# A change to a kernel

A Trainium2 kernel in raw Bass for eight cores. Each change is traced through the code before it is run; then its result is given, and at the end why.

## The inputs

From the reference program:

~~~python
D_MODEL = 1024
BATCH = 1
SEQ = 1024
DEPTH = 2
DEC_BATCH = 8
DEC_SEQ = 4
PAST_LEN = 4096
PAGE_SIZE = 128
D_CONV_A = D_MODEL // 2
D_CONV_B = D_MODEL // 2
CONV_A_WIDTH = 31
CONV_B_WIDTH = 3
N_HEADS = 8
Q_LORA = 384
KV_LORA = 256
QK_NOPE = 128
QK_ROPE = 64
V_DIM = 128
ROPE_THETA = 10000.0
SM_SCALE = (QK_NOPE + QK_ROPE) ** -0.5
Q_BLOCK = 128
D_FF = -(-8 * D_MODEL // (3 * 256)) * 256
N_CONV_LAYERS = (DEPTH + 1) // 2
N_MLA_LAYERS = DEPTH // 2
RMS_EPS = 1e-6
LN_EPS = 1e-5
kernel_name = "hybrid_conformer_shortconv_mla_decoder_step"
~~~

The reference program's inputs, by name, type and shape, before any split over the cores:

~~~text
x_prompt: float32 [1, 1024, 1024]
x_sample: float32 [8, 4, 1024]
state_conv_a: float32 [1, 8, 30, 512]
state_conv_b: float32 [1, 8, 2, 512]
cache_kv_latent: float32 [1, 320, 128, 256]
cache_k_rope: float32 [1, 320, 128, 64]
page_table: int32 [8, 32]
mix_pre_gain: float32 [2, 1024]
mix_post_gain: float32 [2, 1024]
ffn_pre_gain: float32 [2, 1024]
ffn_post_gain: float32 [2, 1024]
w_ffn_gate: float32 [2, 1024, 2816]
w_ffn_up: float32 [2, 1024, 2816]
w_ffn_down: float32 [2, 2816, 1024]
w_in_conv: float32 [1, 1024, 2560]
conv_a_w: float32 [1, 31, 512]
conv_a_b: float32 [1, 512]
ln_a_gain: float32 [1, 512]
ln_a_bias: float32 [1, 512]
conv_b_w: float32 [1, 3, 512]
w_out_conv: float32 [1, 1024, 1024]
w_in_mla: float32 [1, 1024, 704]
q_norm_gain: float32 [1, 384]
w_uq: float32 [1, 384, 1536]
kv_norm_gain: float32 [1, 256]
w_uk: float32 [1, 256, 8, 128]
w_uv: float32 [1, 256, 8, 128]
w_o_mla: float32 [1, 1024, 1024]
~~~

## The kernel

This version passes the check below. Parts that the changes do not touch are left out, as marked.

~~~python
from contextlib import ExitStack
import numpy as np
import concourse.bass as bass
from concourse import mybir
F32 = mybir.dt.float32
F32R = mybir.dt.float32r
I32 = mybir.dt.int32
U32 = mybir.dt.uint32
ALU = mybir.AluOpType
ACT = mybir.ActivationFunctionType
AX_X = mybir.AxisListType.X
CORES = 8
# ... lines 13 to 16 left out
SAMPLE = DEC_BATCH * DEC_SEQ
TOKENS = SEQ + SAMPLE
OWN = SEQ // CORES
OWN_TOKENS = OWN + SAMPLE
# ... lines 21 to 32 left out
HEADS = 8
Q_LORA, KV_LORA, ROPE, NOPE, VDIM = 384, 256, 64, 128, 128
QC, LC = Q_LORA // P, KV_LORA // P
# ... lines 36 to 243 left out
        eng.wait_ge(self.folded, sum(self.gains(i) is not None for i in range(self.first, n + 1)))
# ... lines 245 to 285 left out
def front_stage(nc, c, t):
    mix = c.acc
    with ExitStack() as ctx:
        sb = lambda n, s, d=F32: ctx.enter_context(nc.sbuf_tensor(n, s, d))
# ... lines 290 to 336 left out
        turned, kept = sem("plain_turned"), [sem(f"plain_kept{j}") for j in range(2)]
# ... lines 338 to 408 left out
        def _(pe):
# ... lines 410 to 414 left out
            def turn(i):
                wait_rows(pe, i)
                for half in range(2):
                    if i >= 2:
                        pe.wait_ge(kept[half], i - 1)
# ... lines 420 to 436 left out
            def turn_small():
                pe.wait_ge(kept[0], TILES)
# ... lines 439 to 446 left out
            def first_product(n, g, part=(0, DC)):
                stream.wait(pe, n)
                pe.wait_ge(operand_lo, TILES if g == GROUPS - 1 else -(-c.groups[g].stop // P))
                if g == 1:
                    pe.wait_ge(kept[n], QT)
# ... lines 452 to 492 left out
        def _(act):
# ... lines 494 to 562 left out
            def keep_rows(i):
                act.wait_ge(turned, 2 * i + 2)
                act.copy(c.y[:, 4:8, tile_columns(i)], plain_banks[i % 2][1].rearrange("p (k n) -> p k n", k=4)).then_inc(kept[1], 1)
# ... lines 566 to 649 left out
        def _(dve):
# ... lines 651 to 697 left out
            def keep_rows(i):
                dve.wait_ge(turned, 2 * i + 1 + (i == QT))
                if i == QT:
                    dve.tensor_copy(c.y[:, :, SEQ:TOKENS], plain_banks[i % 2][0][:, 0:DC * SAMPLE].rearrange("p (k n) -> p k n", k=DC)).then_inc(kept[0], 1)
                else:
                    dve.tensor_copy(c.y[:, 0:4, tile_columns(i)], plain_banks[i % 2][0].rearrange("p (k n) -> p k n", k=4)).then_inc(kept[0], 1)
            def norm_rows(i):
                at, p = tile_columns(i), tile_rows(i)
                dve.wait_ge(rstd_spread, i + 1)
                dve.wait_ge(kept[0], i + 1)
                if i < QT:
                    dve.wait_ge(kept[1], i + 1)
# ... lines 710 to 758 left out
def out_stage(nc, c, t):
# ... lines 760 to 765 left out
    with ExitStack() as ctx:
        sb = lambda n, s, d=F32: ctx.enter_context(nc.sbuf_tensor(n, s, d))
# ... lines 768 to 931 left out
class OwnQueries:
    PIECES = GROUPS + 1
    def __init__(self, nc, norm, c, own, stream, first, bank, space):
        sem = lambda n: nc.alloc_semaphore(f"own_{n}")
        self.norm, self.c, self.own, self.stream, self.first = norm, c, own, stream, first
        columns = lambda x: x.rearrange("p (k n) -> p k n", n=OWN_TOKENS)
        self.y = columns(space[:, 0:DC * OWN_TOKENS])
        self.bank = columns(bank[:, 0:QC * OWN_TOKENS])
        at, places = (LC + 1) * TOKENS, []
        for chunks in (QC, DC, 1):
            places.append(columns(c.acc[:].rearrange("p k n -> p (k n)")[:, at:at + chunks * OWN_TOKENS]))
            at += chunks * OWN_TOKENS
        own.acc, own.y_kept, self.rstd = places
        self.picked, self.done, self.root_picked = sem("tokens_picked"), sem("queries_done"), sem("inverse_roots_picked")
    def columns(self, g):
# ... lines 947 to 949 left out
        return pieces + [(slice(OWN, OWN_TOKENS), slice(SEQ - cols.start, TOKENS - cols.start))] * (cols.stop > SEQ)
# ... lines 951 to 969 left out
    def dve(self, dve):
        dve.wait_ge(self.done, 1)
        dve.wait_ge(self.root_picked, self.PIECES)
        dve.tensor_tensor(self.own.acc, self.bank, self.rstd.to_broadcast([P, QC, OWN_TOKENS]), ALU.mult)
# ... lines 974 to 992 left out
def ffn_stage(nc, c, own, t):
# ... lines 994 to 1012 left out
    with ExitStack() as ctx:
        sb = lambda n, s, d=F32: ctx.enter_context(nc.sbuf_tensor(n, s, d))
# ... lines 1015 to 1018 left out
        hidden = sb("hidden", [P, max(TOKENS, DC * OWN_TOKENS)])
# ... lines 1020 to 1614 left out
                for what in ("U2", "U3", "W", "C22", "C21"):
                    join(what, f)
                for part in ("S1", "S3"):
                    sum_weights(part, f + 1)
                if f > FIRST_UNIT:
                    multiply(f, LATE_GROUP)
                if f % 2:
                    sum_weights("S2", f + 1)
                    join("C11", f)
                    low(f, LATE_GROUP)
                    multiply(f, G0)
                    join("C12", f)
                    low(f, G0)
                    multiply(f, G1)
                    low(f, G1)
                    sum_weights("S4", f + 1)
                else:
                    join("C11", f)
                    join("C12", f)
                    multiply(f, G0)
                    for n in range(DC * G):
                        add((f // 2 - 1) * DC * G + n)
                        if f == FIRST_UNIT and n == 9:
                            late_again()
                        if n == 1:
                            multiply(f, G1)
                        if n == 3:
                            sum_weights("S2", f + 1)
                        if n == 7:
                            sum_weights("S4", f + 1)
                    for g in split_groups(f):
                        low(f, g)
            f = LAST_UNIT
            for what in ("U2", "U3", "W", "C22", "C21", "C12"):
                join(what, f)
            multiply(f, G1)
            join("C11", f)
            low(f, G1)
            multiply(f, G0)
            low(f, G0)
            multiply(f, LATE_GROUP)
            low(f, LATE_GROUP)
            for n in range(LAST_DOWN, len(down_tiles)):
                add(n)
                if n == LAST_DOWN + DC + 2:
                    key_norm.fold(dve, 0)
                if n == LAST_DOWN + DC + 4:
                    key_norm.scale(dve, 0)
                    dve.wait_ge(y_back[0], 16)
                    key_norm.share(dve, 0, 1)
                if n == len(down_tiles) - 4:
                    key_norm.fold(dve, 1)
                if n == len(down_tiles) - 2:
                    key_norm.share(dve, LATE, 1)
            key_norm.scale(dve, 1)
            key_norm.fold(dve, 2)
            dve.wait_ge(y_back[1], 16)
            key_norm.share(dve, 1, 1)
            key_norm.share(dve, LATE + 1, 1)
            key_norm.scale(dve, 2)
            dve.wait_ge(y_back[2], 16)
            key_norm.share(dve, 2, 1)
            key_norm.share(dve, LATE + 2, 1)
            for g in range(G):
                key_norm.fold(dve, LATE + g)
                key_norm.invert(dve, LATE + g)
                queries.pick_root(dve, key_norm.rstd, g)
                for n, (b, tile_group) in enumerate(key_tiles):
                    if tile_group == g:
                        dve.wait_ge(key_done, n + 1)
                        dve.tensor_tensor(c.acc[:, b, c.groups[g]], key_banks[n % len(key_banks)][:, 0:c.widths[g]],
                                                key_norm.rstd[:, 0:c.widths[g]], ALU.mult).then_inc(key_taken, 1)
            queries.dve(dve)
        c.w_hi, c.w_lo = hi_slots, lo_slots
def half_runs(t):
    return t["cache_kv_latent"].rearrange("l n (r s) d -> (l n r) (s d)", s=RUN // 2)
def mla_stage(nc, c, own, t, k):
    RING = 5
    PER = 4
    PAIRS = RUN // (2 * PER)
# ... lines 1695 to 1700 stand in the diff
        ps = lambda n, s: ctx.enter_context(nc.psum_tensor(n, s, F32))
        score = [ps(f"score{j}", [P, SEQ]) for j in range(2)]
        turn_bank, out_bank = [ps(f"turn_bank{j}", [P, 512]) for j in range(2)], [ps(f"attended{j}", [P, 512]) for j in range(2)]
        rot = [score[0][:, 0:512], score[0][:, 512:], score[1][:, 0:512]]
        ring = [score[1][:, 512:], turn_bank[0][:], turn_bank[1][:], out_bank[0][:], out_bank[1][:]]
        s_scores, s_probs = sb("s_scores", [P, KEYS + SAMPLE])[:], sb("s_probs", [P, KEYS + SAMPLE])[:]
        later = own.o_lat[:].rearrange("p l h n -> p (l h n)")
        cos, sin, by_cos, by_sin = later[:, 0:TOKENS], later[:, TOKENS:2 * TOKENS], s_probs, s_scores
        later = own.w_uv[:].rearrange("p l n -> p (l n)")
        squares = [later[:, 0:LC * GW], later[:, LC * GW:2 * LC * GW], sb("key_squares", [P, LC * GW])[:]]
        pages, offset, new_empty = sb("pages", [P, 1], I32), sb("run_offset", [P, 3]), sem("s_new_empty")
        primer = sb("exponential_primer", [P, 1])
        key_norms = [Norm(nc, ctx, c, f"keys{g}", [(g, "plain", c.acc, LC, ROW_KVN, k.latent)],
                          (squares[g], sb(f"key_rstd{g}", [P, GW])[:]), rot[g]) for g in range(GROUPS)]
        query_norm = Norm(nc, ctx, own, "queries", [(0, "plain", own.acc, QC, ROW_QN, own.acc)], None, ring[-1])
        raw, key_rows, swap = c.acc[:, LC, :], k.key_rows, k.swap
        index_landed, swap_landed, rope_consts, own_consts = sem("page_table_landed"), sem("swap_landed"), sem("rope_consts"), sem("own_rope_consts")
        ids_set = sem("run_ids_set")
        rotated, sin_set, cos_set, key_set, stored = sem("key_turned"), sem("key_by_sin_set"), sem("key_by_cos_set"), sem("key_set"), c.stored
        prob_rows, prob_turned = sb("prob_rows", [P, 2 * SEQ]), sb("prob_turned", [P, 2 * SEQ])
        q_by_cos, q_by_sin = sb("q_by_cos", [P, HEADS // 2, OWN_TOKENS]), sb("q_by_sin", [P, HEADS // 2, OWN_TOKENS])
        w_ukT = prob_rows[:].rearrange("p (h l) -> p h l", h=HEADS)
        q_nope = prob_turned[:, 0:HEADS * OWN_TOKENS].rearrange("p (h n) -> p h n", h=HEADS)
        q_raw = prob_turned[:, HEADS * OWN_TOKENS:HEADS * OWN_TOKENS * 3 // 2].rearrange("p (h n) -> p h n", h=HEADS // 2)
        by_head = k.w_uq.rearrange("p k (h n) -> p k h n", h=HEADS)
        w_pair, pairs_set = sb("w_uq_rope_pairs", [P, QC, HEADS // 2, P]), sem("rope_pairs_set")
        own_cos, own_sin = sb("own_cos", [P, OWN_TOKENS]), sb("own_sin", [P, OWN_TOKENS])
        done, kept = sem("query_done"), {"act": sem("query_kept_act"), "dve": sem("query_kept_dve")}
        q_cos_set, zeroed, rope_set, y_kept = sem("q_by_cos_set"), sem("q_rope_zeroed"), sem("q_rope_set"), sem("own_residual_kept")
        causal, front = sb("causal_sb", [P, P]), sb("front_sb", [P, CORES])
        prob = [prob_rows[:, j * SEQ:(j + 1) * SEQ] for j in range(2)]
        probT = [prob_turned[:, j * SEQ:(j + 1) * SEQ].rearrange("p (n q) -> p n q", q=P) for j in range(2)]
        out_rows = [sb(f"attended_rows{j}", [P, KV_LORA]) for j in range(2)]
        top, bias, total, inv = (sb(n, [P, QT]) for n in ("row_max", "row_bias", "row_total", "row_inverse"))
        masks, scored, masked, topped, biased = sem("masks_landed"), sem("scored"), sem("masked"), sem("topped"), sem("biased")
        exp_done, summed = sem("exp_done"), sem("attended")
        inverted, out_set, out_turned, out_kept = sem("inverted"), sem("attended_set"), sem("attended_turned"), sem("attended_kept")
        turned, turn_kept = sem("turned"), {"act": sem("turned_kept_act"), "dve": sem("turned_kept_dve")}
        new_mask, own_query = sb("new_mask", [ROWS, SAMPLE]), sb("own_query", [P, 2, ROWS])
        rope_both = sb("q_rope_both", [P, 2, HEADS, SAMPLE])
        s_max, s_bias, s_total = sb("s_row_max", [P, 1]), sb("s_bias", [P, 1]), sb("s_row_total", [P, 1])
        diagonal, query_max, own_max = sb("s_max_diagonal", [P, P]), sb("s_query_max", [P, ROWS]), sb("s_own_max", [P, ROWS])
        s_inv, s_rows = sb("s_inverse", [ROWS, 1]), sb("s_out_rows", [ROWS, KV_LORA])
        new_probT = sb("s_new_prob_turned", [P, ROWS])
        spots = [k.query_weights[:, j * HALF_KEYS:(j + 1) * HALF_KEYS] for j in range(10)]
        keysT = [dict(zip(((0, 0), (0, 1), (1, 0), (1, 1), "rope"), spots[5 * j:5 * j + 5])) for j in range(2)]
        s_probT = k.query_weights[:, 10 * HALF_KEYS:10 * HALF_KEYS + KEYS].rearrange("p (n q) -> p n q", q=P)
        s_score = [score[j][:, 512:] for j in range(2)]
        s_out, s_sum = score[0][0:ROWS, 0:KV_LORA], score[0][0:ROWS, 512:513]
        s_consts, crossed, both_zeroed, q_half_set = sem("s_consts"), sem("q_rope_crossed"), sem("s_zeroed"), sem("q_rope_half_set")
        s_scored, s_score_kept, new_scored = sem("s_scored"), sem("s_score_kept"), sem("s_new_scored")
        maxed, diagonal_set, query_maxed, own_set, s_biased = (sem(f"s_{n}") for n in (
            "row_maxed", "diagonal_set", "query_maxed", "own_max_set", "biased"))
        s_exp_done, batch_done, s_inverted, s_out_set = sem("s_exp_done"), sem("s_batch_done"), sem("s_inverted"), sem("s_out_set")
        block = ctx.enter_context(nc.Block())
        items = [(("turn", h), "act") for h in range(HEADS)]
        for first in (0, HEADS // 2):
# ... lines 1758 to 1764 stand in the diff
        def item_bank(key):
            return ring[item_at[key] % RING]
        def kept_by(key):
            who = items[item_at[key]][1]
            return kept[who], sum(w == who for _, w in items[:item_at[key] + 1])
        turns = [(g, list(range(a, min(a + 4, g + 1)))) for g in range(QT) for a in range(0, g + 1, 4)]
        of_tile = [[n for n, (x, _) in enumerate(turns) if x == g] for g in range(QT)]
        def key_uses(m):
            return [(("keys", m, (0, 0)), "act"), (("keys", m, (0, 1)), "dve"), (("keys", m, (1, 0)), "act"),
                    (("keys", m, (1, 1)), "dve"), (("keys", m, "rope"), "act")]
        def prob_uses(g):
            return [(("probs", n), "act") for n in of_tile[g]]
        uses = prob_uses(0) + key_uses(0) + prob_uses(1) + key_uses(1) + key_uses(2) + prob_uses(2) + key_uses(3) + prob_uses(3)
        uses += [(("new_scores",), "dve")] + prob_uses(4) + [(("spread",), "dve")] + prob_uses(5)
        uses += [(("s_probs", 0), "act"), (("s_probs", 1), "dve"), (("new_probs",), "dve")] + prob_uses(6) + prob_uses(7) + [(("s_out",), "dve")]
        use_at = {x: n for n, (x, _) in enumerate(uses)}
        def use_bank(key):
            return turn_bank[use_at[key] % 2]
        def use_kept(key):
            who = uses[use_at[key]][1]
            return turn_kept[who], sum(w == who for _, w in uses[:use_at[key] + 1])
        def wait_bank(pe, key):
            n = use_at[key]
            if n >= 2:
                pe.wait_ge(*use_kept(uses[n - 2][0]))
        @block.sync
        def _(sp):
            sp.dma_start(pages[:], t["pages"]).then_inc(index_landed, 16)
            sp.dma_start(offset[:], t["run_offset"]).then_inc(index_landed, 16)
            sp.dma_start(swap[:], t["rope_swap"]).then_inc(swap_landed, 16)
            sp.dma_start(k.w_uk, t["w_uk"].rearrange("l (k p) h n -> p (l k) (h n)", p=P)).then_inc(k.w_uk_landed, 16)
            w_uq, part = t["w_uq"].rearrange("l (k p) n -> p (l k) n", p=P), HEADS // 2 * (NOPE + ROPE)
            for j in range(2):
                sp.dma_start(k.w_uq[:, :, j * part:(j + 1) * part], w_uq[:, :, j * part:(j + 1) * part]).then_inc(k.w_uq_landed[j], 16)
            sp.dma_start(cos, t["rope_cos"]).then_inc(rope_consts, 16)
            sp.dma_start(sin, t["rope_sin"]).then_inc(rope_consts, 16)
            sp.dma_start(own_cos[:], t["own_cos"]).then_inc(own_consts, 16)
            sp.dma_start(own_sin[:], t["own_sin"]).then_inc(own_consts, 16)
            sp.dma_start(causal[:], t["causal"]).then_inc(masks, 16)
            sp.dma_start(front[:], t["front"]).then_inc(masks, 16)
            sp.dma_start(new_mask[:], t["new_mask"]).then_inc(s_consts, 16)
            sp.dma_start(own_query[:], t["own_query"]).then_inc(s_consts, 16)
            sp.wait_ge(both_zeroed, 1)
            sp.wait_ge(rope_set, 3)
            for j in range(2):
                sp.dma_start(rope_both[(1 - j) * ROPE:(2 - j) * ROPE, 1 - j, j::2, :], k.q_rope_s[j * ROPE:(j + 1) * ROPE]).then_inc(crossed, 16)
            sp.wait_ge(*kept_by(("new_rows", 0)))
            sp.dma_start(t["new_kv_latent_prompt"].rearrange("(n p) d -> p n d", p=P), k.rows[:]).then_inc(stored, 16)
            sp.dma_start(t["new_kv_latent_sample"], k.new_rows[:]).then_inc(stored, 16)
            sp.wait_ge(*kept_by(("new_key_rows", 0)))
            sp.dma_start(t["new_k_rope_prompt"].rearrange("(n p) d -> p n d", p=P), key_rows[:, 0:QT, :]).then_inc(stored, 16)
            sp.dma_start(t["new_k_rope_sample"], key_rows[0:SAMPLE, QT, :]).then_inc(stored, 16)
            for landed in k.cache_landed:
                sp.wait_ge(landed, 16)
            sp.wait_ge(scored, 1)
            sp.dma_start(own.w_uv[:], t["w_uv"].rearrange("l (k p) h n -> p (l k) (h n)", p=P)).then_inc(own.w_uv_landed, 16)
            sp.wait_ge(y_kept, 1)
            sp.wait_ge(stored, 16 * (STATE_STORES + LATENT_STORES))
            sp.dma_start(own.w_o, t["w_o_mla"][0].rearrange("(k p) n -> p k n", p=P)).then_inc(own.w_o_landed, 16)
        @block.tensor
        def _(pe):
            def start_item(key):
                n = item_at[key]
                if n >= RING:
                    pe.wait_ge(*kept_by(items[n - RING][0]))
                return ring[n % RING]
            def turn(h):
                b = start_item(("turn", h))
                if h == 0:
                    pe.wait_ge(k.w_uk_landed, 16)
                for l in range(LC):
                    mm = pe.transpose(b[:, l * P:(l + 1) * P], k.w_uk[:, l, h * NOPE:(h + 1) * NOPE], c.ident[:])
                mm.then_inc(done, 1)
            def nope(h):
                b = start_item(("nope", h))
                if h % (HEADS // 2) == 0:
                    pe.wait_ge(k.w_uq_landed[h // (HEADS // 2)], 16)
                for x in range(QC):
                    mm = pe.matmul(b[:, 0:OWN_TOKENS], by_head[:, x, h, 0:NOPE], own.acc[:, x, :], start=(x == 0), stop=(x == QC - 1))
                mm.then_inc(done, 1)
            def rope(p):
# ... lines 1846 to 1848 left out
                for x in range(QC):
                    mm = pe.matmul(b[:, 0:OWN_TOKENS], w_pair[:, x, p, :], own.acc[:, x, :], start=(x == 0), stop=(x == QC - 1))
                mm.then_inc(done, 1)
            def swap_pair(p):
                b = start_item(("swap", p))
                pe.wait_ge(*kept_by(("rope", p)))
                pe.matmul(b[:, 0:OWN_TOKENS], swap[:], q_raw[:, p, :], start=True, stop=True).then_inc(done, 1)
            def latent(h):
                b = start_item(("latent", h))
                if h == 0:
                    pe.wait_ge(*kept_by(("nope", HEADS - 1)))
                for l in range(LC):
                    mm = pe.matmul(b[:, l * OWN_TOKENS:(l + 1) * OWN_TOKENS], w_ukT[:, h, l * P:(l + 1) * P], q_nope[:, h, :],
                                   start=True, stop=True)
                mm.then_inc(done, 1)
            def turn_rows(i):
                b = start_item(("rows", i))
                for j in range(2):
                    for l in range(LC):
                        mm = pe.transpose(b[:, (LC * j + l) * P:(LC * j + l + 1) * P], k.latent[:, l, (2 * i + j) * P:(2 * i + j + 1) * P], c.ident[:])
                mm.then_inc(done, 1)
            def turn_new_rows():
                b = start_item(("new_rows", 0))
                for l in range(LC):
                    mm = pe.transpose(b[0:SAMPLE, l * P:(l + 1) * P], k.latent[:, l, SEQ:TOKENS], c.ident[:])
# ... lines 1874 to 1885 left out
            for g in range(GROUPS):
                pe.wait_ge(key_norms[g].root_set, 1)
                pe.matmul(rot[g][:, 0:c.widths[g]], swap[:], raw[:, c.groups[g]], start=True, stop=True).then_inc(rotated, 1)
# ... lines 1889 to 1900 left out
            for h in range(HEADS):
                latent(h)
            def scores(g):
# ... lines 1904 to 1907 left out
                for a in range(0, (g + 1) * P, 512):
                    keys = slice(a, min(a + 512, (g + 1) * P))
                    for l in range(LC):
                        pe.matmul(score[g % 2][:, keys], k.q_lat[:, l, g].rearrange("p h q -> p (h q)"), k.latent[:, l, keys],
# ... lines 1912 to 1972 left out
            def score_new():
                wait_bank(pe, ("new_scores",))
                new_score = use_bank(("new_scores",))[0:ROWS, 0:SAMPLE]
                for l in range(LC):
                    pe.matmul(new_score, k.q_lat_s[:, l].rearrange("p h s -> p (h s)"), k.latent[:, l, SEQ:TOKENS], start=(l == 0), stop=False)
# ... lines 1978 to 2007 left out
                                   start=True, stop=True)
                mm.then_inc(turned, 1)
            for h in (HEADS - 2, HEADS - 1):
                pe.wait_ge(*kept_by(("latent", h)))
            for norm in key_norms:
                pe.wait_ge(norm.scaled, 1)
            pe.wait_ge(key_set, 1)
            pe.wait_ge(rope_set, 3)
            scores(0)
            scores(1)
            for i in range(QT // 2):
                turn_rows(i)
            turn_new_rows()
            turn_key_rows()
            pe.wait_ge(*kept_by(("new_key_rows", 0)))
            turn_probs(0)
            scores(2)
            attend(0)
            turn_keys(0)
            turn_probs(1)
            scores(3)
            attend(1)
            turn_out(0)
            turn_keys(1)
            score_keys(0)
            turn_keys(2)
            score_keys(1)
            turn_probs(2)
            turn_keys(3)
            scores(4)
            attend(2)
            turn_out(1)
            score_keys(2)
            turn_probs(3)
            score_keys(3)
            score_new()
            attend(3)
            turn_out(2)
            scores(5)
            turn_probs(4)
            scores(6)
            spread_max()
            attend(4)
            turn_out(3)
            turn_probs(5)
            scores(7)
            attend(5)
            turn_out(4)
            turn_s_probs()
            turn_probs(6)
            attend(6)
            turn_out(5)
            turn_probs(7)
            attend_cache()
            attend(7)
            turn_out(6)
            turn_s_out()
            turn_out(7)
        @block.scalar
        def _(act):
            def item(key):
                act.wait_ge(done, item_at[key] + 1)
                return item_bank(key)
            def exponential(g):
                act.wait_ge(biased, g + 1)
                if g >= 2:
                    act.wait_ge(turned, use_at["probs", of_tile[g - 2][-1]] + 1)
                n = (g + 1) * P
                act.activation(prob[g % 2][:, 0:n], score[g % 2][:, 0:n], ACT.Exp, bias=bias[:, g:g + 1], scale=SM_SCALE,
                               accum_out=total[:, g:g + 1]).then_inc(exp_done, 1)
            query_norm.square(act, 0)
            for norm in key_norms:
                norm.square(act, 0)
            query_norm.root(act, 0)
            for norm in key_norms:
                norm.root(act, 0)
            for h in range(HEADS):
                act.copy(w_ukT[:, h, :], item(("turn", h))[:, 0:KV_LORA]).then_inc(kept["act"], 1)
            for first in (0, HEADS // 2):
                for h in range(first, first + HEADS // 2):
# ... lines 2088 to 2094 stand in the diff
            act.activation(primer[:], c.eps[:, 0:1], ACT.Exp)
            for i in range(QT // 2):
                act.copy(k.rows[:, 2 * i:2 * i + 2, :].rearrange("p a d -> p (a d)"), item(("rows", i))).then_inc(kept["act"], 1)
                if i == 1:
                    exponential(0)
            act.copy(k.new_rows[:], item(("new_rows", 0))[0:SAMPLE, 0:KV_LORA]).then_inc(kept["act"], 1)
            act.copy(key_rows[:, 0:QT, :].rearrange("p a d -> p (a d)"), item(("key_rows", 0))).then_inc(kept["act"], 1)
            act.copy(key_rows[0:SAMPLE, QT, :], item(("new_key_rows", 0))[0:SAMPLE, 0:ROPE]).then_inc(kept["act"], 1)
            def keep_probs(g):
                if g >= 2:
                    act.wait_ge(summed, g - 1)
                for n in of_tile[g]:
                    act.wait_ge(turned, use_at["probs", n] + 1)
                    tiles = turns[n][1]
                    act.copy(probT[g % 2][:, tiles[0]:tiles[-1] + 1, :],
                             use_bank(("probs", n))[:, 0:len(tiles) * P].rearrange("p (n q) -> p n q", q=P)).then_inc(turn_kept["act"], 1)
            def keep_out(g):
                act.wait_ge(out_turned, g + 1)
                act.copy(own.o_lat[:, :, :, g * k.per:(g + 1) * k.per],
                         out_bank[g % 2][:, KV_LORA:].rearrange("p (l h q) -> p l h q", l=LC, h=HEADS)).then_inc(out_kept, 1)
            def keep_keys(m):
                if m >= 2:
                    act.wait_ge(s_scored, m - 1)
                for what in ((0, 0), (1, 0), "rope"):
                    act.wait_ge(turned, use_at["keys", m, what] + 1)
                    act.copy(keysT[m % 2][what], use_bank(("keys", m, what))[:]).then_inc(turn_kept["act"], 1)
            exponential(1)
            keep_probs(0)
            exponential(2)
            keep_keys(0)
            keep_probs(1)
            exponential(3)
            keep_out(0)
            keep_keys(1)
            keep_keys(2)
            keep_probs(2)
            keep_keys(3)
            exponential(4)
            keep_out(1)
            keep_probs(3)
            keep_out(2)
            exponential(5)
            keep_probs(4)
            exponential(6)
            keep_out(3)
            keep_probs(5)
            act.wait_ge(s_biased, 1)
            act.activation(s_probs, s_scores, ACT.Exp, bias=s_bias[:], scale=SM_SCALE, accum_out=s_total[:]).then_inc(s_exp_done, 1)
            exponential(7)
            keep_out(4)
            act.wait_ge(turned, use_at["s_probs", 0] + 1)
            act.copy(s_probT[:, 0:PER, :], use_bank(("s_probs", 0))[:].rearrange("p (n q) -> p n q", q=P)).then_inc(turn_kept["act"], 1)
            keep_probs(6)
            keep_out(5)
            keep_probs(7)
            keep_out(6)
            keep_out(7)
        @block.gpsimd
        def _(pool):
            pool.memset(k.q_rope[:], 0.0).then_inc(zeroed, 1)
            pool.memset(rope_both[:], 0.0).then_inc(both_zeroed, 1)
            pool.tensor_copy(own.y[:], own.y_kept).then_inc(y_kept, 1)
            for j in range(2):
                pool.wait_ge(k.w_uq_landed[j], 16)
                pool.tensor_copy(w_pair[:, :, j * (HEADS // 4):(j + 1) * (HEADS // 4), :].rearrange("p k h (j r) -> p k (h j) r", j=2),
                                 by_head[:, :, j * (HEADS // 2):(j + 1) * (HEADS // 2), NOPE:]).then_inc(pairs_set, 1)
            def fetch(n):
                dst, src = ((k.cache[0], half_runs(t)), (k.cache[1], half_runs(t)),
                            (k.cache_rope, t["cache_k_rope"].rearrange("l n (r s) d -> (l n r) (s d)", s=RUN)))[n]
                pool.indirect_dma_start(dst[:], None, src, bass.IndirectOffsetOnAxis(ap=k.run_ids[:, n:n + 1], axis=0)
                                        ).then_inc(k.cache_landed[n], 16)
            pool.wait_ge(ids_set, 3)
            fetch(0)
            fetch(2)
            pool.wait_ge(rope_consts, 32)
            pool.tensor_tensor(by_cos, raw, cos, ALU.mult).then_inc(cos_set, 1)
            pool.wait_ge(own_consts, 32)
            for p in range(HEADS // 2):
                pool.wait_ge(*kept_by(("rope", p)))
                pool.tensor_tensor(q_by_cos[:, p, :], q_raw[:, p, :], own_cos[:], ALU.mult).then_inc(q_cos_set, 1)
            fetch(1)
            pool.wait_ge(key_set, 1)
            pool.memset(s_scores[:, KEYS:KEYS + SAMPLE], NEG).then_inc(new_empty, 1)
        @block.vector
        def _(dve):
            def item(key):
                dve.wait_ge(done, item_at[key] + 1)
                return item_bank(key)
            dve.wait_ge(index_landed, 32)
            for n, per_page in enumerate((2 * RUNS_PER_PAGE, 2 * RUNS_PER_PAGE, RUNS_PER_PAGE)):
                dve.tensor_scalar(k.run_ids[:, n:n + 1], pages[:], float(per_page), offset[:, n:n + 1], ALU.mult, ALU.add).then_inc(ids_set, 1)
            query_norm.scale(dve, 0)
            for norm in key_norms:
                norm.scale(dve, 0)
            dve.wait_ge(rope_consts, 32)
# ... lines 2190 to 2201 stand in the diff
            dve.tensor_tensor(k.q_rope_s[:], q_by_cos[:, :, OWN:], q_by_sin[:, :, OWN:], ALU.add).then_inc(rope_set, 1)
            for j in range(2):
# ... lines 2204 to 2210 stand in the diff
            def bound(g):
                n = (g + 1) * P
                dve.wait_ge(scored, g + 1)
                dve.tensor_tensor(score[g % 2][:, g * P:n], score[g % 2][:, g * P:n], causal[:], ALU.add).then_inc(masked, 1)
                if g == 0:
                    dve.wait_ge(masked, 1)
                dve.tensor_tensor(score[g % 2][:, 0:CORES], score[g % 2][:, 0:CORES], front[:], ALU.add).then_inc(masked, 1)
                dve.wait_ge(masked, 2 * g + 2)
                dve.tensor_reduce(top[:, g:g + 1], score[g % 2][:, 0:n], AX_X, ALU.max).then_inc(topped, 1)
                dve.wait_ge(topped, g + 1)
                dve.tensor_scalar(bias[:, g:g + 1], top[:, g:g + 1], -SM_SCALE, None, ALU.mult).then_inc(biased, 1)
            def scale_out(g):
                dve.wait_ge(exp_done, g + 1)
                dve.reciprocal(inv[:, g:g + 1], total[:, g:g + 1]).then_inc(inverted, 1)
                dve.wait_ge(inverted, g + 1)
                dve.wait_ge(summed, g + 1)
                if g >= 2:
                    dve.wait_ge(out_turned, g - 1)
                dve.tensor_scalar(out_rows[g % 2][:], out_bank[g % 2][:, 0:KV_LORA], inv[:, g:g + 1], None, ALU.mult).then_inc(out_set, 1)
            def keep_keys(m):
                if m >= 2:
                    dve.wait_ge(s_scored, m - 1)
                for what in ((0, 1), (1, 1)):
                    dve.wait_ge(turned, use_at["keys", m, what] + 1)
                    dve.tensor_copy(keysT[m % 2][what], use_bank(("keys", m, what))[:]).then_inc(turn_kept["dve"], 1)
            def keep_half(half):
# ... lines 2237 to 2242 stand in the diff
            dve.wait_ge(s_consts, 32)
            bound(0)
            bound(1)
            bound(2)
            scale_out(0)
            keep_keys(0)
            bound(3)
            scale_out(1)
            keep_keys(1)
            keep_keys(2)
            keep_half(0)
            keep_keys(3)
            bound(4)
            scale_out(2)
            keep_half(1)
            dve.wait_ge(turned, use_at[("new_scores",)] + 1)
            dve.wait_ge(new_empty, 1)
            dve.tensor_tensor(s_scores[0:ROWS, KEYS:KEYS + SAMPLE], use_bank(("new_scores",))[0:ROWS, 0:SAMPLE], new_mask[:],
                              ALU.add).then_inc(turn_kept["dve"], 1)
            scale_out(3)
            dve.wait_ge(s_score_kept, 2)
            dve.wait_ge(*use_kept(("new_scores",)))
            dve.tensor_reduce(s_max[:], s_scores, AX_X, ALU.max).then_inc(maxed, 1)
            dve.wait_ge(maxed, 1)
            dve.tensor_scalar(diagonal[:], c.ident[:], s_max[:], None, ALU.mult).then_inc(diagonal_set, 1)
            bound(5)
            dve.wait_ge(turned, use_at[("spread",)] + 1)
            dve.tensor_reduce(query_max[:], use_bank(("spread",))[:, 0:P].rearrange("p (g q) -> p q g", q=ROWS), AX_X, ALU.max).then_inc(turn_kept["dve"], 1)
            dve.wait_ge(*use_kept(("spread",)))
            dve.tensor_tensor(own_max[:], query_max[:], own_query[:, 0, :], ALU.mult).then_inc(own_set, 1)
            dve.wait_ge(own_set, 1)
            dve.tensor_reduce(s_bias[:], own_max[:], AX_X, ALU.add).then_inc(s_biased, 1)
            bound(6)
            scale_out(4)
            bound(7)
            scale_out(5)
            dve.wait_ge(turned, use_at["s_probs", 1] + 1)
            dve.tensor_copy(s_probT[:, PER:2 * PER, :], use_bank(("s_probs", 1))[:].rearrange("p (n q) -> p n q", q=P)).then_inc(turn_kept["dve"], 1)
            dve.wait_ge(turned, use_at[("new_probs",)] + 1)
            dve.tensor_copy(new_probT[0:SAMPLE, :], use_bank(("new_probs",))[0:SAMPLE, 0:ROWS]).then_inc(turn_kept["dve"], 1)
            scale_out(6)
            dve.wait_ge(batch_done, 1)
            dve.reciprocal(s_inv[:], s_sum).then_inc(s_inverted, 1)
            dve.wait_ge(s_inverted, 1)
            dve.tensor_scalar(s_rows[:], s_out, s_inv[:], None, ALU.mult).then_inc(s_out_set, 1)
            scale_out(7)
            dve.wait_ge(turned, use_at[("s_out",)] + 1)
            dve.tensor_copy(own.o_lat[:, :, :, OWN:], use_bank(("s_out",))[:, 0:LC * ROWS].rearrange("p (l h s) -> p l h s", l=LC, h=HEADS)
                            ).then_inc(turn_kept["dve"], 1)
def own_layer_stage(nc, c, t):
    RING = 4
    PAIRS = FC // 2
    PER = 3
    BANKS = -(-DC // PER)
    N = c.tokens
    HALF = DC // 2
    with ExitStack() as ctx:
        sb = lambda n, s, d=F32: ctx.enter_context(nc.sbuf_tensor(n, s, d))
        sem = lambda n: nc.alloc_semaphore(n)
        ps = lambda n, s: ctx.enter_context(nc.psum_tensor(n, s, F32))
        value = sb("own_value", [P, HEADS, N])
        w_gate, w_up = ([sb(f"w_{n}{s}", [P, DC, 2 * P]) for s in range(RING)] for n in ("gate", "up"))
        w_down = [sb(f"w_down{s}", [P, 2, D]) for s in range(RING)]
        hidden = [sb(f"own_hidden{s}", [P, N]) for s in range(2)]
        rows, squares, operand = sb("out_rows", [P, 2, D]), sb("own_norm_squares", [P, DC, N]), sb("own_operand", [P, DC, N])
        rstd, out_rstd, primer = sb("own_norm_rows", [P, N])[:], sb("out_norm_columns", [P, 2]), sb("root_primer", [P, 2])
        chunk_bank = [ps(f"chunks{b}", [P, PER, N]) for b in range(BANKS)]
        pair_bank = ps("own_pairs", [P, 4, 512])
        gate_bank, up_bank = [pair_bank[:, s, :] for s in (0, 1)], [pair_bank[:, s, :] for s in (2, 3)]
        total = ps("own_total", [P, 512])
        sample_total = chunk_bank[0][0:SAMPLE, 0, 0:1]
        landed = {n: [sem(f"w_{n}{s}_landed") for s in range(RING)] for n in ("gate", "up", "down")}
        values_done, values_kept, mixed = sem("values_done"), sem("values_kept"), sem("chunks_mixed")
        mix_squared, mix_gained, mix_scaled, mix_added, gained = (sem(f"own_{n}") for n in (
            "mix_squared", "mix_gained", "mix_scaled", "mix_added", "gained"))
        residual_squared, squares_summed, root_set, rstd_set = (sem(f"own_{n}") for n in (
            "residual_squared", "squares_summed", "root_set", "rstd_set"))
        gate_scaled, silu_scaled = sem("own_gate_scaled"), sem("own_silu_scaled")
        gate_done, up_done, silu_done, hidden_set, down_done = (sem(f"own_{n}") for n in ("gate_done", "up_done", "silu_done", "hidden_set", "down_done"))
        residual_turned, residual_kept = sem("residual_turned"), sem("residual_rows_kept")
# ... lines 2323 to 2525 left out
def trunk(nc, t):
    c, own = Chip(ALL_GROUPS), Chip([slice(0, OWN_TOKENS)])
    c.stored = own.stored = nc.alloc_semaphore("outputs_stored")
    start = nc.snapshot_sems()
    with ExitStack() as ctx:
        sb = lambda n, s, d=F32: ctx.enter_context(nc.sbuf_tensor(n, s, d))
# ... lines 2532 to 2552 left out
        own.y = sb("own_residual", [P, DC, OWN_TOKENS])
        own.o_lat, own.w_uv, own.w_uv_landed = sb("attended_latents", [P, LC, HEADS, OWN_TOKENS]), sb("w_uv_sb", [P, LC, HEADS * VDIM]), nc.alloc_semaphore("w_uv_landed")
        own.w_o, own.w_o_landed = c.acc[:, :, 0:D], nc.alloc_semaphore("w_o_landed")
        with ExitStack() as mla:
# ... lines 2557 to 2559 left out
            k.latent, k.key, k.rows = msb("latent", [P, LC, TOKENS]), msb("key", [P, TOKENS]), msb("latent_rows", [P, QT, KV_LORA])
            k.new_rows, k.swap = msb("new_rows", [SAMPLE, KV_LORA]), msb("swap_sb", [P, P])
# ... lines 2562 to 2573 left out
        own.acc = sb("own_summed", [P, DC, OWN_TOKENS])
# ... lines 2575 to 2580 left out
def _constants():
# ... lines 2582 to 2584 left out
    swap = np.zeros((ROPE, ROPE), f)
    for r in range(half):
        swap[half + r, r] = -1.0
        swap[r, half + r] = 1.0
# ... lines 2589 to 2592 left out
    shared = {
        "ident": np.eye(P, dtype=f),
        "rope_swap": np.kron(np.eye(2, dtype=f), swap),
# ... lines 2596 to 2601 left out
    for core in range(CORES):
# ... lines 2603 to 2607 left out
        cores.append({
            "rope_cos": cos, "rope_sin": sin,
            "own_cos": np.ascontiguousarray(cos[:, mine]), "own_sin": np.ascontiguousarray(sin[:, mine]),
# ... lines 2611 to 2613 left out
def kernel(**inputs):
# ... lines 2615 to 2618 left out
    given = {n: np.asarray(a) for n, a in inputs.items()}
    shared, cores = _constants()
    shared.update({n: np.ascontiguousarray(a) for n, a in given.items() if n not in split})
    arrays = []
    for core in range(CORES):
# ... lines 2624 to 2630 left out
        arrays.append({f"in_{n}": a for n, a in mine.items()})
    t = {}
    for name, a in arrays[0].items():
# ... lines 2634 to 2646 left out
~~~

## The check

Each version is built for the chip and then run in the instruction-level simulator with its race detector on. The run must end, and the outputs must be finite and agree with the reference within bounds. A version can fail by a data race, a semaphore race, a deadlock, NaN or inf, wrong values, a read of memory that it has not written, or a refusal by the build. The simulator fills memory that was never written with NaN and refuses most reads of bytes that still belong to an earlier tile.

## Change 1, to the kernel above

~~~diff
--- before.py
+++ after.py
@@ -1695,6 +1695,7 @@
     ROWS = HEADS * DEC_SEQ
     HALF_KEYS = PER * P
     KEYS = 2 * HALF_KEYS
+    LATENTS_BY_DVE = (5, 7)
     with ExitStack() as ctx:
         sb = lambda n, s, d=F32: ctx.enter_context(nc.sbuf_tensor(n, s, d))
         sem = lambda n: nc.alloc_semaphore(n)
@@ -1758,7 +1759,7 @@
             items += [(("nope", h), "act") for h in range(first, first + HEADS // 2)]
             items += [(("rope", p), "act") for p in range(first // 2, first // 2 + HEADS // 4)]
         items += [(("swap", p), "dve") for p in range(HEADS // 2)]
-        items += [(("latent", h), ("act", "dve")[h % 2]) for h in range(HEADS)]
+        items += [(("latent", h), "dve" if h in LATENTS_BY_DVE else "act") for h in range(HEADS)]
         items += [(("rows", i), "act") for i in range(QT // 2)] + [(("new_rows", 0), "act")]
         items += [(("key_rows", 0), "act"), (("new_key_rows", 0), "act")]
         item_at = {x: n for n, (x, _) in enumerate(items)}
@@ -2088,7 +2089,7 @@
                     act.copy(q_nope[:, h, :], item(("nope", h))[:, 0:OWN_TOKENS]).then_inc(kept["act"], 1)
                 for p in range(first // 2, first // 2 + HEADS // 4):
                     act.copy(q_raw[:, p, :], item(("rope", p))[:, 0:OWN_TOKENS]).then_inc(kept["act"], 1)
-            for h in range(0, HEADS, 2):
+            for h in (h for h in range(HEADS) if h not in LATENTS_BY_DVE):
                 both = item(("latent", h))[:, 0:LC * OWN_TOKENS].rearrange("p (l n) -> p l n", l=LC)
                 act.copy(k.q_lat[:, :, :, h, :], both[:, :, 0:OWN].rearrange("p l (g q) -> p l g q", g=QT))
                 act.copy(k.q_lat_s[:, :, h, :], both[:, :, OWN:]).then_inc(kept["act"], 1)
@@ -2190,12 +2191,12 @@
             for g in range(GROUPS):
                 dve.wait_ge(rotated, g + 1)
                 dve.tensor_tensor(by_sin[:, c.groups[g]], rot[g][:, 0:c.widths[g]], sin[:, c.groups[g]], ALU.mult).then_inc(sin_set, 1)
+            dve.wait_ge(own_consts, 32)
+            for p in range(HEADS // 2):
+                dve.tensor_tensor(q_by_sin[:, p, :], item(("swap", p))[:, 0:OWN_TOKENS], own_sin[:], ALU.mult).then_inc(kept["dve"], 1)
             dve.wait_ge(sin_set, GROUPS)
             dve.wait_ge(cos_set, 1)
             dve.tensor_tensor(k.key[:], by_cos, by_sin, ALU.add).then_inc(key_set, 1)
-            dve.wait_ge(own_consts, 32)
-            for p in range(HEADS // 2):
-                dve.tensor_tensor(q_by_sin[:, p, :], item(("swap", p))[:, 0:OWN_TOKENS], own_sin[:], ALU.mult).then_inc(kept["dve"], 1)
             dve.wait_ge(*kept_by(("swap", HEADS // 2 - 1)))
             dve.wait_ge(q_cos_set, HEADS // 2)
             dve.wait_ge(zeroed, 1)
@@ -2204,7 +2205,7 @@
                 half = slice(j * ROPE, (j + 1) * ROPE)
                 dve.tensor_tensor(k.q_rope[half, :, j::2, :], *(x[half, :, 0:OWN].rearrange("p h (g q) -> p g h q", g=QT) for x in (q_by_cos, q_by_sin)),
                                   ALU.add).then_inc(rope_set, 1)
-            for h in range(1, HEADS, 2):
+            for h in LATENTS_BY_DVE:
                 both = item(("latent", h))[:, 0:LC * OWN_TOKENS].rearrange("p (l n) -> p l n", l=LC)
                 dve.tensor_copy(k.q_lat[:, :, :, h, :], both[:, :, 0:OWN].rearrange("p l (g q) -> p l g q", g=QT))
                 dve.tensor_copy(k.q_lat_s[:, :, h, :], both[:, :, OWN:]).then_inc(kept["dve"], 1)
@@ -2237,6 +2238,7 @@
                 dve.wait_ge(s_scored, 2 * half + 2)
                 dve.tensor_copy(s_scores[:, half * HALF_KEYS:(half + 1) * HALF_KEYS], s_score[half]).then_inc(s_score_kept, 1)
             dve.wait_ge(both_zeroed, 1)
+            dve.wait_ge(rope_set, 1)
             for j in range(2):
                 dve.tensor_copy(rope_both[j * ROPE:(j + 1) * ROPE, j, j::2, :], k.q_rope_s[j * ROPE:(j + 1) * ROPE]).then_inc(q_half_set, 1)
             dve.wait_ge(masks, 32)
~~~

### Trace

1. The hunks, in order.
 - `LATENTS_BY_DVE = (5, 7)` is a new Python tuple in `mla_stage`.
 - The owners of the eight `("latent", h)` items become act for 0,1,2,3,4,6 and dve for 5,7. This feeds `kept_by`.
 - The act latent loop now runs over the six heads outside the tuple, writing `k.q_lat` and `k.q_lat_s`.
 - The four DVE `q_by_sin` products and `dve.wait_ge(own_consts, 32)` move ahead of the `k.key` add.
 - The DVE latent loop runs over 5 and 7.
 - `dve.wait_ge(rope_set, 1)` is added before the `rope_both` copies.

2. Item numbers: turns 0-7, nope 0-3 at 8-11, rope 0-1 at 12-13, nope 4-7 at 14-17, rope 2-3 at 18-19, swaps 20-23, latents 24-31, rows 32-35, new_rows 36, key_rows 37, new_key_rows 38. Does each engine drain its items in list order? Act runs turn, nope, rope, nope, rope, then latents 0,1,2,3,4,6, then rows. DVE runs swaps 0-3, then latents 5 and 7. Both match the list, so `sum(w == who ...)` counts the right increments.

3. Counts. Act has 8+8+4 = 20 before the latents, so latent 0 gives 21, latent 4 gives 25, latent 6 gives 26 and rows 0 gives 27. On `kept["dve"]` swap 3 is 4, latent 5 is 5 and latent 7 is 6. Each loop body increments once, on its second copy.

4. Ring reuse with five banks. Latent 0 (24) waits for item 19, rope 3, act 20. Latent 1 (25) waits for swap 0, dve 1. Latent 4 (28) waits for swap 3, dve 4. Latent 5 (29, bank 4) waits for latent 0, act 21. Latent 7 (31, bank 1) waits for latent 2, act 23. Rows 2 (34) waits for latent 5, dve 5; new_rows (36) waits for latent 7, dve 6. Could PE overwrite a bank still being read? Each wait names that bank's last reader, and the increment sits on the second of two copies in a FIFO queue, so the bank stays guarded.

5. Do the scores see every head? PE waits `for h in (HEADS - 2, HEADS - 1)`: latent 6 at act 26 and latent 7 at dve 6. The first covers heads 0-4 and 6, the second 5 and 7. One wait still falls on each engine; had both landed on one engine, the other's heads would have been uncovered. `("act")` and `("dve")` remain split here.

6. Do act's new writes for heads 1 and 3 come too early for some older user of those bytes? The placement of `k.q_lat` is left out. The per-head slices interleave within the same buffer, and act already writes heads 0 and 2 there. Inputs: PE's `latent(0)` waits for nope 7, which also follows all turns on act, so `w_ukT` and `q_nope` are written.

7. The moved DVE products. Each reads a swap bank after `done >= item_at + 1` (21 to 24), and `own_sin` after 32. Is there a cycle? `swap_pair(p)` waits on act's rope copy and on ring items 15-18, all act. The printed `rotated` matmuls depend on `root_set`. None needs `key_set`, which PE waits for only before `scores(0)`. Pool's `by_cos` needs `rope_consts` and the earlier fetches behind `ids_set`, which DVE increments first. Lines 1889-1900 of PE are left out. Moving swap drains earlier releases latents 1-4 sooner, and no loop forms on the printed lines.

8. Later users of `key`: the add still waits for `sin_set` at GROUPS and `cos_set` at 1. `scores(0)` overwrites `rot` banks only after `key_set`, hence after the `by_sin` reads. Pool's memset of `s_scores` also waits for `key_set`. `q_by_sin` has its own buffer, and its sum into `k.q_rope_s` still waits for swap 3 (dve 4) and `q_cos_set` at 4. Operands are one PSUM tensor and one SBUF tensor, legal on VectorE.

9. The scratch aliases: `w_ukT` lies in `prob_rows`, first overwritten by `exponential(0)`, which follows `biased`, then `scored`, then PE's latents. `q_raw` lies in `prob_turned`. Pool's reads reach PE through `q_cos_set`, DVE and `rope_set` 3, before act's `keep_probs(0)`. These chains hold with the new split.

10. Can `rope_set >= 1` be met by the wrong increment? Three DVE instructions increment it, the `k.q_rope_s` add first, and the Trainium skill's PSUM page gives VectorE a strict FIFO queue. It is incremented earlier in the same stream, so it cannot hang, and it strengthens the same-engine read of `k.q_rope_s`. The crossing DMAs write other halves of `rope_both`.

11. Weighing: no fault is found. The riskiest access is PE reading `k.q_lat` with heads split six to two; `pe.wait_ge(*kept_by(("latent", h)))` for 6 and 7 closes it. What remains is hidden placement and PE order in omitted lines. The forecast is a pass.

Verdict before the run: it passes the check (chance of passing: 92 in 100).

### Result

The version passed the check. It also gave the right result on a Trainium2 chip.

## Why change 1 passed

A near version failed with a data race:

~~~text
RaceCondition: Single-core race (core 0)
READ(q_rope_sample) without proper synchronization with prior op WRITE(q_rope_sample) which is DVE instruction #1032, but this READ is only synchronized with DVE instructions through #1030.
Prior Instruction I-14438 : DVE TensorTensor wait:S[q_rope_zeroed]>=1 out=[dt.float32@q_rope_sample_set:[[16, 128], [1, 16]]] in=[dt.float32@q_by_cos_set+128:[[528, 128], [132, 4], [1, 4]], dt.float32@q_by_sin_set+128:[[528, 128], [132, 4], [1, 4]]] op=AluOpType.add  update:S[q_rope_set]++1
[cut]
~~~

From that version to this one:

~~~diff
--- before.py
+++ after.py
@@ -2239,4 +2239,5 @@
                 dve.tensor_copy(s_scores[:, half * HALF_KEYS:(half + 1) * HALF_KEYS], s_score[half]).then_inc(s_score_kept, 1)
             dve.wait_ge(both_zeroed, 1)
+            dve.wait_ge(rope_set, 1)
             for j in range(2):
                 dve.tensor_copy(rope_both[j * ROPE:(j + 1) * ROPE, j, j::2, :], k.q_rope_s[j * ROPE:(j + 1) * ROPE]).then_inc(q_half_set, 1)
~~~

The tightest spot is VectorE reading its own result. The add that writes `k.q_rope_s` increments `rope_set` to 1, and the `rope_both` copies read it later on the same engine. The Trainium skill's VectorE page says the DRAIN does not make a same-engine read-after-write safe; the stale reads it measured were between consecutive instructions, and here others stand between, but the race detector asks for a semaphore all the same.

The kernel before the change had no direct wait. With odd heads on DVE, latent 6 (item 30) reused the bank of latent 1 (item 25), so PE waited for `kept["dve"]` at 5. That count came from a DVE copy behind the add. DVE's wait for latent 7, `done` at 32, then brought this order back to DVE.

Now latents 5, 6 and 7 wait for latents 0, 1 and 2, all act. The last DVE count that PE needs before `done` reaches 32 is swap 3, count 4, from an instruction ahead of the add. The detour is gone.

The near version shows it. The message names the write as DVE #1032 and the read as ordered only through #1030. In the printed order swap 3, the `k.key` add and the `k.q_rope_s` add are consecutive, so #1030 is likely swap 3. `dve.wait_ge(rope_set, 1)` closes the gap: the add is the first DVE instruction to increment that semaphore. The near version on a chip: not run.

The trace in hindsight. The forecast was right. Steps 2 to 5 settle ring reuse and the two-engine split, and their counts hold on recount: act 21 to 26, dve 5 and 6.

Step 10 met the deciding line but tested it only for a hang and a wrong increment, and said that it "strengthens" the read. It did not ask what had ordered that read before, although step 4 already listed latent 6's neighbours. Without the line the version races. Step 11 therefore named a lesser access as the riskiest.

Step 7 noted that PE lines are left out, and step 6 that the placement of `k.q_lat` is; the clean simulator run settles both doubts for the simulator, and the correct chip run agrees.

To carry over. When ring items change the engine that drains them, recompute which counts the producer's bank-reuse waits still carry back to each engine, and check every same-engine read-after-write that relied on that detour for a wait of its own.
